# A change to a kernel

A Trainium2 kernel in Tile for eight cores. Each change is traced through the code before it is run; then its result is given, and at the end why.

## The inputs

From the reference program:

~~~python
D_MODEL = 1024
BATCH = 1
SEQ = 256
DEPTH = 2
GRID_W = 64
CTX_LEN = 256
EPS = 1e-6
CONV_A_DIM = 512
CONV_A_WIDTH = 31
CONV_B_DIM = 512
CONV_B_WIDTH = 3
EA_VAL = 0
EA_GATE = EA_VAL + CONV_A_DIM
EB_B = EA_GATE + CONV_A_DIM
EB_C = EB_B + CONV_B_DIM
EB_H = EB_C + CONV_B_DIM
EVEN_IN = EB_H + CONV_B_DIM
MLA_HEADS = 8
MLA_NOPE = 64
MLA_ROPE = 32
MLA_V = 64
Q_LORA = 384
KV_LORA = 256
MLA_SCALE = (MLA_NOPE + MLA_ROPE) ** -0.5
AXIS_DIM = MLA_ROPE // 2
AXIS_PAIRS = AXIS_DIM // 2
ROPE_BASE = 10000.0
Q_BLOCK = 128
POOL_WINDOWS = (2, 4, 8, 16)
POOL_GROUP = 128
POOL_DIM = POOL_GROUP * len(POOL_WINDOWS)
KV_OFF = Q_LORA
KR_OFF = KV_OFF + KV_LORA
POOL_OFF = KR_OFF + MLA_ROPE
ODD_IN = POOL_OFF + POOL_DIM
MIX_OUT = 1024
N_GROUPS = 4
EXPERTS_PER_GROUP = 4
N_EXPERTS = N_GROUPS * EXPERTS_PER_GROUP
TOP_K = 2
D_EXPERT = 512
N_EVEN = (DEPTH + 1) // 2
N_ODD = DEPTH // 2
kernel_name = 'hybrid_conv_mla_pool_hmoe_diffusion_prefix'
~~~

The reference program's inputs, by name, type and shape, before any split over the cores:

~~~text
x: bfloat16 [1, 256, 1024]
c: bfloat16 [1, 1024]
ctx: bfloat16 [1, 256, 1024]
c_ctx: bfloat16 [1024]
w_mod: bfloat16 [2, 1024, 6144]
b_mod: bfloat16 [2, 6144]
norm_g: bfloat16 [2, 2, 1024]
ev_w_in: bfloat16 [1, 1024, 2560]
ev_conv_a_w: bfloat16 [1, 31, 512]
ev_conv_a_b: bfloat16 [1, 512]
ev_ln_a_g: bfloat16 [1, 512]
ev_ln_a_b: bfloat16 [1, 512]
ev_conv_b_w: bfloat16 [1, 3, 512]
ev_w_out: bfloat16 [1, 1024, 1024]
od_w_in: bfloat16 [1, 1024, 1184]
od_q_norm_g: bfloat16 [1, 384]
od_w_uq: bfloat16 [1, 384, 768]
od_kv_norm_g: bfloat16 [1, 256]
od_w_ukv: bfloat16 [1, 256, 1024]
od_w_pool: bfloat16 [1, 4, 128, 128]
od_b_pool: bfloat16 [1, 4, 128]
od_s_pool: bfloat16 [1, 512]
od_w_out: bfloat16 [1, 1024, 1024]
moe_wg: bfloat16 [2, 1024, 4]
moe_bg: bfloat16 [2, 4]
moe_we: bfloat16 [2, 1024, 16]
moe_be: bfloat16 [2, 16]
moe_w1: bfloat16 [2, 16, 1024, 512]
moe_w3: bfloat16 [2, 16, 1024, 512]
moe_w2: bfloat16 [2, 16, 512, 1024]
final_g: bfloat16 [1024]
~~~

## The kernel

This version passes the check below. Parts that the changes do not touch are left out, as marked.

~~~python
import ml_dtypes
import numpy as np
import concourse.bass as bass
from concourse import mybir
BF = mybir.dt.bfloat16
F32 = mybir.dt.float32
FP = mybir.dt.float16
ALU = mybir.AluOpType
ACT = mybir.ActivationFunctionType
AX = mybir.AxisListType
ALL = ("core_a", "core_b", "hbm")
GROUPS = [list(range(8))]
EPS = 1e-6
MLA_SCALE = 96 ** -0.5
CAP = 28
HC = CAP // 2
# ... lines 17 to 49 left out
def kernel(tc, ins, outs):
# ... lines 51 to 69 left out
    with tc.sbuf_pool(name="wt", bufs=1) as wp, tc.sbuf_pool(name="sb", bufs=1) as sb, \
            tc.psum_pool(name="ps", bufs=8) as pp:
        def psum(shape, dt=F32):
            return pp.tile(shape, dt, tag="ps", name="ps")
        queue = []
        marker = [None]
        def after(inst, other, why="order"):
            tc.add_manual_dep(inst.ins, other.ins.name,
                              mybir.DependencyInfo(mybir.DependencyClass.Sync, mybir.DependencyReason.DATA), reason=why)
        def load(out, in_, lag=3):
# ... lines 80 to 83 left out
            if queue:
                tc.add_manual_dep(d.ins, queue[-1].ins.name,
# ... lines 86 to 88 left out
            queue.append(d)
            return d
        def log_exp_table(prev=None):
            t = nc.scalar.preload_act_table_set("natural_log_exp_and_others")
            if prev is not None:
                after(t, prev)
        ct = sb.tile([128, 2, 8], BF, name="ct")
# ... lines 96 to 105 stand in the diff
            src = ins["x"][0] if i < 2 else ins["ctx"][0]
            nc.scalar.dma_start(out=t[:], in_=src[(i % 2) * 128:(i % 2 + 1) * 128, :])
            xt.append(t)
        ident = sb.tile([128, 128], BF, name="ident")
        nc.gpsimd.dma_start(out=ident[:], in_=d_ident[:, :])
        prow = sb.tile([64, 128], BF, name="prow")
        nc.gpsimd.dma_start(out=prow[0:32, :], in_=ins["norm_g"].rearrange("a b (k p) -> (a b k) p", p=128))
        pid_pl = nc.gpsimd.partition_id()
        for j in range(2):
# ... lines 115 to 120 stand in the diff
            load(wma[:, j, :, :], wmsrc[0][:, :, bass.ds(pid_sp * 128 + 1024 * j, 128)])
        win = sb.tile([128, 8, 5, 64], BF, name="win", tag="big1")
        for j in (1, 0, 4, 3, 2):
            load(win[:, :, j, :],
                 ins["ev_w_in"][0].rearrange("(k p) n -> p k n", p=128)[:, :, bass.ds(pid_sp * 64 + 512 * j, 64)])
        prow2 = sb.tile([32, 128], BF, name="prow2")
        load(prow2[0:4, :], ins["b_mod"][0, bass.ds(pid_sp * 512 + 2048, 512)].rearrange("(k p) -> k p", p=128), lag=4)
        load(prow2[4:10, :], ins["b_mod"][1, bass.ds(pid_sp * 768, 768)].rearrange("(k p) -> k p", p=128), lag=4)
        wmb = wp.tile([128, 8, 512], BF, name="wmb", tag="slotA")
        for h in range(2):
            load(wmb[:, 4 * h:4 * h + 4, :], wmsrc[0][:, 4 * h:4 * h + 4, bass.ds(pid_sp * 512 + 2048, 512)])
        xown = sb.tile([64, 1024], BF, name="xown", tag="t2k", bufs=8)
        load(xown[0:32, :], ins["x"][0, bass.ds(pid_sp * 32, 32), :], lag=4)
        load(xown[32:64, :], ins["ctx"][0, bass.ds(pid_sp * 32, 32), :], lag=4)
        qrow2 = sb.tile([32, 64], BF, name="qrow2")
        load(qrow2[0:8, :], ins["ev_ln_a_g"].rearrange("a (k p) -> (a k) p", p=64), lag=4)
        load(qrow2[8:16, :], ins["ev_ln_a_b"].rearrange("a (k p) -> (a k) p", p=64), lag=4)
        load(qrow2[16:24, :], ins["od_b_pool"].rearrange("a g (k p) -> (a g k) p", p=64), lag=4)
        load(qrow2[24:32, :], ins["od_s_pool"].rearrange("a (k p) -> (a k) p", p=64), lag=4)
        load(prow2[10:13, :], ins["od_q_norm_g"].rearrange("a (k p) -> (a k) p", p=128), lag=4)
        load(prow2[13:15, :], ins["od_kv_norm_g"].rearrange("a (k p) -> (a k) p", p=128), lag=4)
        load(prow2[15:23, :], ins["final_g"].rearrange("(k p) -> k p", p=128), lag=4)
        wout0 = wp.tile([128, 8, 1024], BF, name="wout0")
        for h in range(2):
            for g in range(2):
                load(wout0[64 * h:64 * h + 64, 4 * g:4 * g + 4, :],
                     ins["ev_w_out"][0, 512 * h + 256 * g:512 * h + 256 * g + 256, :].rearrange("(r c) n -> c r n", c=64))
# ... lines 148 to 154 left out
        def load_router(l):
# ... lines 156 to 159 left out
            load(b[:, 4:20], ins["moe_be"][l:l + 1, :], lag=4)
        load_router(0)
        ltri = wp.tile([64, 64], BF, name="ltri")
        load(ltri[:], d_ltri[:, :], lag=4)
        iota = wp.tile([64, ROUNDS * CAP], BF, name="iota")
        load(iota[:], d_iota[:, :], lag=4)
        moew = {}
        def load_moe(l, e, nm):
            if nm == "w2":
                t = wp.tile([128, 4, 1024], BF, name=f"m{nm}{l}{e}", tag=f"m{nm}{e}")
            else:
                t = wp.tile([128, 8, 512], BF, name=f"m{nm}{l}{e}", tag=f"m{nm}{e}")
            nk = 4 if nm == "w2" else 8
            src = ins["moe_" + nm][l, e].rearrange("(k p) n -> p k n", p=128)
            for h in range(2):
                sl = slice(h * nk // 2, (h + 1) * nk // 2)
                load(t[:, sl, :], src[:, sl, :], lag=2)
            moew[nm, l, e] = t
# ... lines 178 to 182 left out
        epst = sb.tile([128, 1], F32, name="epst")
        nc.vector.memset(epst[:], EPS)
        cth = sb.tile([128, 2, 8], F32, name="cth")
        nc.scalar.activation(cth[:], ct[:], ACT.Exp, scale=-1.0)
        nc.vector.tensor_scalar(cth[:], cth[:], 1.0, None, op0=ALU.add)
        nc.vector.reciprocal(cth[:], cth[:])
# ... lines 189 to 204 stand in the diff
        nc.vector.tensor_copy(pcol[:, 0:34], pc_ps[:, 0:34])
        def norm_g(l, j):
            o = (l * 2 + j) * 8
            return pcol[:, o:o + 8]
        def mod_part(w, nt, wk, col, nm):
            mp = psum([128, nt, 2])
            for m in range(nt):
                for k in range(8):
                    nc.tensor.matmul(mp[:, m, :], wk(m, k), sil[:, :, k], start=(k == 0), stop=(k == 7))
            mown = sb.tile([128, nt, 2], F32, name=f"mown{nm}")
            nc.vector.tensor_tensor(mown[:], mp[:], pcol[:, col:col + nt].unsqueeze(2).to_broadcast([128, nt, 2]), op=ALU.add)
            mall = sb.tile([128, 8, 2 * nt], F32, name=f"mall{nm}")
            with tc.collective(replica_groups=GROUPS, shared_outs=[mall[:]], sems=1) as cc:
                inc = cc.remote_dma_broadcast_einops(mall[:], mown[:].rearrange("p a b -> p (a b)"), remote_sem=cc.sems[0],
                                                     repeat="R p f -> S p R f")
                cc.wait_inc(cc.sems[0], inc, acquire=[mall[:]])
            return mall[:].rearrange("p r (m s) -> p r m s", s=2)
        modt = {}
        def mod(l, j):
            if (l, j) == (0, 0) or (l, j) == (0, 1):
                return modt["a"][:, :, j, :]
            if l == 0:
                return modt["b"].rearrange("p r m s -> p (r m) s")[:, 8 * (j - 2):8 * (j - 2) + 8, :]
            return modt["c"].rearrange("p r m s -> p (r m) s")[:, 8 * j:8 * j + 8, :]
        g1s = {}
        def make_g1s(l, j):
            t = sb.tile([128, 8, 2], F32, name=f"g1s{l}{j}")
            nc.vector.scalar_tensor_tensor(t[:], mod(l, 1 + 3 * j), 1.0,
                                           norm_g(l, j).unsqueeze(2).to_broadcast([128, 8, 2]),
                                           op0=ALU.add, op1=ALU.mult)
# ... lines 235 to 285 stand in the diff
        nc.vector.memset(bpad[:], 0.0)
        tg = sb.tile([128, 256], F32, name="tg")
        tgi = nc.scalar.activation(tg[:], up[1][:], ACT.Tanh, scale=0.5)
        nc.vector.scalar_tensor_tensor(apad[:, 15:271], tg[:], 1.0, up[0][:], op0=ALU.add, op1=ALU.mult)
        log_exp_table(tgi)
        hbs = sb.tile([128, 256], F32, name="hbs")
        nc.scalar.copy(hbs[:], up[4][:])
        nc.vector.tensor_tensor(bpad[:, 1:257], hbs[:], up[3][:], op=ALU.mult)
        gbs = sb.tile([128, 256], F32, name="gbs")
        nc.scalar.copy(gbs[:], up[2][:])
        cva = psum([128, 256])
        for k in range(31):
            nc.tensor.matmul(cva[:], diag[:, k, :], apad[:, k:k + 256], start=(k == 0), stop=(k == 30))
        cvb = psum([128, 256])
        for k in range(3):
            nc.tensor.matmul(cvb[:], diag[:, 31 + k, :], bpad[:, k:k + 256], start=(k == 0), stop=(k == 2))
        am = sb.tile([128, 256], FP, name="am")
        nc.scalar.activation(am[:], cva[:], ACT.Identity, bias=qcol[:, 34:35])
        bm = sb.tile([128, 256], FP, name="bm")
        nc.vector.tensor_tensor(bm[:], gbs[:], cvb[:], op=ALU.mult)
        mix = sb.tile([128, 8, 64], FP, name="mix")
        acv = sb.tile([128, 8, 32], FP, name="acv")
        with tc.collective(replica_groups=GROUPS, shared_outs=[mix[:], acv[:]], sems=2) as cc:
            inc = cc.remote_dma_broadcast_einops(acv[:], am[:], remote_sem=cc.sems[0],
                                                 rearrange="R p (S t) -> S p R t", sizes={"t": 32})
            incb = 0
            for s in range(2):
                incb += cc.remote_dma_broadcast_einops(
                    mix[64:128, :, 32 * s:32 * s + 32], bm[64 * s:64 * s + 64, :],
                    remote_sem=cc.sems[1], rearrange="R p (S t) -> S p R t", sizes={"t": 32})
            cc.wait_inc(cc.sems[0], inc, acquire=[acv[:]])
            cc.wait_inc(cc.sems[1], incb, acquire=[mix[:]])
        xop = psum([128, 8, 64], BF)
        for dt in range(8):
# ... lines 320 to 325 stand in the diff
            nc.vector.memset(bones[64 * h:64 * h + 64, 64 * h:64 * h + 64], 1.0 / 512)
        st = psum([128, 32])
        for r in range(8):
            lni = nc.tensor.matmul(st[:], bones[:], acv[:, r, :], start=(r == 0), stop=(r == 7))
        marker[0] = lni
# ... lines 331 to 335 left out
        nc.vector.tensor_tensor(xc[:], acv[:], st[:].unsqueeze(1).to_broadcast([128, 8, 32]), op=ALU.subtract)
        xsq = sb.tile([128, 8, 32], BF, name="xsq")
        nc.scalar.activation(xsq[:], xc[:], ACT.Square)
# ... lines 339 to 342 left out
        nc.scalar.activation(lr[:], st2[:], ACT.Ln, bias=epst[:])
        nc.scalar.activation(lr[:], lr[:], ACT.Exp, scale=-0.5)
        nc.vector.tensor_tensor(xc[:], xc[:], lr[:].unsqueeze(1).to_broadcast([128, 8, 32]), op=ALU.mult)
        nc.vector.tensor_tensor(xc[:], xc[:], qcol[:, 35:43].unsqueeze(2).to_broadcast([128, 8, 32]), op=ALU.mult)
        nc.vector.tensor_tensor(xc[:], xc[:], qcol[:, 43:51].unsqueeze(2).to_broadcast([128, 8, 32]), op=ALU.add)
# ... lines 348 to 359 left out
        def residual(yp, gate, x, ns, nm):
            n = 32 * ns
            t = sb.tile([128, 8, n], F32, name="rt_" + nm, tag="t2k", bufs=8)
            nc.vector.tensor_tensor(t[:].rearrange("p a (s t) -> p a s t", s=ns), yp[:].rearrange("p a (s t) -> p a s t", s=ns),
                                    bc_mod(gate, ns), op=ALU.mult)
            o = sb.tile([128, 8, n], F32, name="x_" + nm, tag="xres", bufs=3)
            nc.vector.tensor_tensor(o[:], t[:], x, op=ALU.add)
            return o
        def rms(x, kt, n, nm):
            sq = sb.tile([128, kt, n], BF, name="sq_" + nm)
            nc.scalar.activation(sq[:], x, ACT.Square)
            p = psum([128, n])
            for k in range(kt):
                nc.tensor.matmul(p[:], ones[:], sq[:, k, :], start=(k == 0), stop=(k == kt - 1))
            r = sb.tile([128, n], F32, name="r_" + nm)
            nc.scalar.activation(r[:], p[:], ACT.Ln, scale=1.0 / (128 * kt), bias=epst[:])
            nc.scalar.activation(r[:], r[:], ACT.Exp, scale=-0.5)
            return r
        def modulate(x, l, j, ns, nm):
# ... lines 379 to 383 left out
            hb = sb.tile([128, 8, n], FP, name="hb_" + nm)
# ... lines 385 to 432 left out
        def moe(hb, l, ns, mid):
            n = 32 * ns
            N = 8 * n
            hall = sb.tile([128, 8, 8, n], FP, name=f"hall{l}", tag="big0")
            gt, _ = router(hb, l, n)
            mid(0)
            gall = sb.tile([64, 8, 2], BF, name=f"gall{l}")
            with tc.collective(replica_groups=GROUPS, shared_outs=[hall[:], gall[0:n]], sems=2) as cc:
                inc = cc.remote_dma_broadcast_einops(hall[:].rearrange("p r a t -> p r (a t)"), hb[:].rearrange("p a t -> p (a t)"),
                                                     remote_sem=cc.sems[0], repeat="R p f -> S p R f")
                ing = cc.remote_dma_broadcast_einops(gall[0:n], gt[0:n, :], remote_sem=cc.sems[1],
                                                     rearrange="R p (S e) -> S p R e", sizes={"e": 2})
                cc.wait_inc(cc.sems[0], inc, acquire=[hall[:]])
                cc.wait_inc(cc.sems[1], ing, acquire=[gall[0:n]])
# ... lines 447 to 465 left out
                        gb = sb.tile([128, 8, n], F32, name=f"gb{l}{e}", tag="t2k", bufs=8)
# ... lines 467 to 486 left out
            red = sb.tile([128, 8, 8 * n], BF, name=f"red{l}", tag="big0")
            with tc.collective(replica_groups=GROUPS, shared_outs=[red[:]], sems=1) as cc:
                inc = cc.remote_dma_broadcast_einops(red[:], part[:].rearrange("p r a t -> p r (a t)"), remote_sem=cc.sems[0],
                                                     rearrange="R p S f -> S p R f")
                cc.wait_inc(cc.sems[0], inc, acquire=[red[:]])
            sp = psum([128, 8, n])
            for r in range(8):
                ri = nc.tensor.matmul(sp[:].rearrange("p a t -> p (a t)"), ident[:], red[:, r, :], start=(r == 0), stop=(r == 7))
            mid(4, ri)
            return sp
        def experts0(hb, mid):
# ... lines 498 to 512 left out
            def dispatch(rd):
                sel = sb.tile([64, 16, CAP], FP, name="sel")
                nc.vector.tensor_tensor(sel[:], iota[:, rd * CAP:(rd + 1) * CAP].unsqueeze(1).to_broadcast([64, 16, CAP]),
                                        posm[:].unsqueeze(2).to_broadcast([64, 16, CAP]), op=ALU.is_equal)
                if rd == 0:
                    nc.vector.reduce_max(mp[:], posm[:], axis=AX.X)
                    nc.vector.tensor_scalar(ov[:], mp[:].to_broadcast([64, 2]), float(CAP), None, op0=ALU.is_gt)
# ... lines 520 to 522 left out
                dispt = sb.tile([128, 2, 8, 2, 4, CAP], FP, name="dispt", tag="big1")
                disp = [dispt[:, h] for h in range(2)]
                for dt in range(8):
                    dp = psum([128, 16 * CAP])
                    nc.tensor.matmul(dp[:], htok[:, dt, :], sel[:].rearrange("t e c -> t (e c)"), start=True, stop=True)
                    dst = disp[dt // 4][:, :, :, dt % 4, :].rearrange("p s e c -> p (s e) c")
                    dpv = dp[:].rearrange("p (a c) -> p a c", c=CAP)
                    if dt % 2 == 0:
                        nc.scalar.copy(dst, dpv)
                    else:
                        nc.vector.tensor_copy(dst, dpv)
                gott = sb.tile([128, 2, 8, 2, 4, CAP], FP, name="gott", tag="big0")
                got = [gott[:, h] for h in range(2)]
                outs_ = [got[0], got[1]] + ([ova[:]] if rd == 0 else [])
                with tc.collective(replica_groups=GROUPS, shared_outs=outs_, sems=len(outs_)) as cc:
                    incs = []
                    for h in range(2):
                        incs.append(cc.remote_dma_broadcast_einops(
                            got[h].rearrange("p r e a c -> p r (e a c)"), disp[h].rearrange("p s e a c -> p s (e a c)"),
                            remote_sem=cc.sems[h], rearrange="R p S f -> S p R f"))
                    if rd == 0:
                        incs.append(cc.remote_dma_broadcast_einops(ova[:], ovn[:], remote_sem=cc.sems[2], repeat="R p f -> S p R f"))
# ... lines 545 to 551 stand in the diff
                for e in range(2):
                    for j in range(2):
                        nc.vector.tensor_tensor(gsel[:, e, j], selv[:, e, :, j, :], gtv[:, e, :].unsqueeze(2).to_broadcast([64, 8, HC]),
                                                op=ALU.mult)
# ... lines 556 to 567 stand in the diff
                    for f in range(4):
                        p1 = psum([128, 8, CAP])
                        for k in range(8):
                            hm = nc.tensor.matmul(p1[:], moew["w1", 0, e][:, k, f * 128:(f + 1) * 128], got[k // 4][:, :, e, k % 4, :],
                                                  start=(k == 0), stop=(k == 7))
                        if e == 0 and f == 0:
                            mid(1, hm)
                        p3 = psum([128, 8, CAP])
                        for k in range(8):
                            nc.tensor.matmul(p3[:], moew["w3", 0, e][:, k, f * 128:(f + 1) * 128], got[k // 4][:, :, e, k % 4, :],
                                             start=(k == 0), stop=(k == 7))
                        t1 = sb.tile([128, 8, CAP], F32, name="ts1", bufs=2)
                        si = nc.scalar.activation(t1[:], p1[:], ACT.Silu)
# ... lines 581 to 587 stand in the diff
                            for f in range(4):
                                nc.tensor.matmul(yo[:], hid[:, f, j].rearrange("p r c -> p (r c)"),
                                                 moew["w2", 0, e][:, f, 512 * hh:512 * hh + 512], start=(f == 0), stop=(f == 3))
                            if hh == 0:
                                nc.scalar.copy(ys[2 * e + j][:, 512 * hh:512 * hh + 512], yo[:])
                            else:
                                nc.vector.tensor_copy(ys[2 * e + j][:, 512 * hh:512 * hh + 512], yo[:])
                    mid(2 + e)
                log_exp_table(si)
                with tc.collective(replica_groups=GROUPS, shared_outs=[back[:]], sems=4) as cc:
                    incs = []
                    for i in range(4):
                        incs.append(cc.remote_dma_broadcast_einops(back[:, i, :], ys[i][:], remote_sem=cc.sems[i],
# ... lines 601 to 621 stand in the diff
        late = {}
        def mid0(i, inst=None):
            if i == 1:
                marker[0] = inst
                load_moe(0, 1, "w2")
            elif i == 2:
                wmc = wp.tile([128, 8, 768], BF, name="wmc", tag="slotB")
# ... lines 629 to 631 left out
                modt["c"] = mod_part(wmc, 6, lambda m, k: wmc[:, k, m * 128:(m + 1) * 128], 38, "c")
                make_g1s(1, 0)
                make_g1s(1, 1)
                wodi = wp.tile([128, 8, 1184], BF, name="wodi", tag="slotB")
                src = ins["od_w_in"][0].rearrange("(k p) n -> p k n", p=128)
                for h in range(4):
                    load(wodi[:, 2 * h:2 * h + 2, :], src[:, 2 * h:2 * h + 2, :])
                late["wodi"] = wodi
                wuq0 = wp.tile([128, 3, 96], BF, name="wuq0")
                load(wuq0[:], ins["od_w_uq"][0].rearrange("(k p) n -> p k n", p=128))
                wukv = wp.tile([128, 2, 128], BF, name="wukv")
                load(wukv[:], ins["od_w_ukv"][0].rearrange("(k p) n -> p k n", p=128))
                wpl = wp.tile([128, 4, 128], BF, name="wpl")
                load(wpl[:], ins["od_w_pool"][0].rearrange("g c d -> c g d"))
                qtab_t = wp.tile([128, 256], F32, name="qtab_t")
                load(qtab_t[:], d_qtab[:, :])
                kc_t = wp.tile([128, 64], F32, name="kc_t")
                load(kc_t[64:128, :], d_kcos[bass.ds(pid_sp, 1), :, :].rearrange("a p f -> (a p) f"))
                ks_t = wp.tile([128, 64], F32, name="ks_t")
                load(ks_t[64:128, :], d_ksin[bass.ds(pid_sp, 1), :, :].rearrange("a p f -> (a p) f"))
# ... lines 652 to 669 stand in the diff
        wuq = wp.tile([128, 3, 128], BF, name="wuq")
        nc.vector.tensor_copy(wuq[:, :, 0:96], wuq0[:])
        def rot_cols(dst, s, eng):
            for a in range(2):
                eng.tensor_scalar(dst[:, :, a * 16:a * 16 + 8], s[:, :, a * 16 + 8:a * 16 + 16], -1.0, None, op0=ALU.mult)
                eng.tensor_copy(dst[:, :, a * 16 + 8:a * 16 + 16], s[:, :, a * 16:a * 16 + 8])
        rot_cols(wuq[:, :, 96:128], wuq0[:, :, 64:96], nc.vector)
        wkr = wp.tile([128, 8, 128], BF, name="wkr")
        for h in range(2):
# ... lines 679 to 794 stand in the diff
        yp = out_proj(wout1, mix1, 32)
        x3 = residual(yp, mod(1, 2), x2[:, :, 0:32], 1, "d")
        hb = modulate(x3, 1, 1, 1, "d")
        def mid1(i, inst=None):
            if i == 1:
                marker[0] = inst
                for nm in ("w1", "w3", "w2"):
                    load_moe(1, 1, nm)
        sp = moe(hb, 1, 1, mid1)
        x4 = residual(sp, mod(1, 5), x3[:], 1, "e")
        r = rms(x4[:], 8, 32, "f")
        o = sb.tile([128, 8, 32], F32, name="of")
        nc.vector.tensor_tensor(o[:], x4[:], r[:].unsqueeze(1).to_broadcast([128, 8, 32]), op=ALU.mult)
        ob = sb.tile([128, 8, 32], BF, name="ob")
        nc.vector.tensor_tensor(ob[:], o[:], pcol[:, 49:57].unsqueeze(2).to_broadcast([128, 8, 32]), op=ALU.mult)
        otp = psum([32, 8, 128], BF)
        for dt in range(8):
            nc.tensor.transpose(otp[:, dt, :], ob[:, dt, :], ident[:])
        ot = sb.tile([32, 1024], BF, name="ot", tag="t2k", bufs=8)
        nc.vector.tensor_copy(ot[:], otp[:].rearrange("p a b -> p (a b)"))
        oall = wp.tile([32, 8, 1024], BF, name="oall", tag="slotB")
        with tc.collective(replica_groups=GROUPS, shared_outs=[oall[:]], sems=1) as cc:
            inc = cc.remote_dma_broadcast_einops(oall[:], ot[:], remote_sem=cc.sems[0], repeat="R p f -> S p R f")
            cc.wait_inc(cc.sems[0], inc, acquire=[oall[:]])
        nc.scalar.dma_start(out=outs[0][0].rearrange("(r p) f -> p r f", p=32), in_=oall[:])
~~~

## The check

Each version is built for the chip and then run in the instruction-level simulator with its race detector on. The run must end, and the outputs must be finite and agree with the reference within bounds. A version can fail by a data race, a semaphore race, a deadlock, NaN or inf, wrong values, a read of memory that it has not written, or a refusal by the build. The simulator fills memory that was never written with NaN and refuses most reads of bytes that still belong to an earlier tile. Tile gives a tile its slot at its first write; tiles of one tag take their slots in the order in which the code first writes them, while other ready work may be reordered; a deadlock over slots is found when the kernel is built.

## Change 1, to the kernel above

~~~diff
--- before.py
+++ after.py
@@ -96,10 +96,6 @@
         nc.scalar.dma_start(out=ct[:, 0, :], in_=ins["c"][0].rearrange("(p k) -> p k", p=128))
         nc.scalar.dma_start(out=ct[:, 1, :], in_=ins["c_ctx"][:].rearrange("(p k) -> p k", p=128))
         log_exp_table()
-        qrow = sb.tile([72, 64], BF, name="qrow")
-        nc.scalar.dma_start(out=qrow[0:31, :], in_=ins["ev_conv_a_w"][0])
-        nc.scalar.dma_start(out=qrow[31:34, :], in_=ins["ev_conv_b_w"][0])
-        nc.scalar.dma_start(out=qrow[34:35, :], in_=ins["ev_conv_a_b"][:, :])
         xt = []
         for i in range(4):
             t = sb.tile([128, 1024], BF, name=f"xt{i}", tag="t2k", bufs=8)
@@ -115,6 +111,10 @@
             nc.gpsimd.dma_start(out=prow[32 + j:33 + j, :], in_=ins["b_mod"][0:1, bass.ds(pid_pl * 128 + 1024 * j, 128)])
         identh = sb.tile([128, 128], FP, name="identh")
         nc.gpsimd.dma_start(out=identh[:], in_=d_identh[:, :])
+        qrow = sb.tile([72, 64], BF, name="qrow")
+        nc.gpsimd.dma_start(out=qrow[0:31, :], in_=ins["ev_conv_a_w"][0])
+        nc.gpsimd.dma_start(out=qrow[31:34, :], in_=ins["ev_conv_b_w"][0])
+        nc.gpsimd.dma_start(out=qrow[34:35, :], in_=ins["ev_conv_a_b"][:, :])
         wmsrc = [ins["w_mod"][l].rearrange("(p k) n -> p k n", p=128) for l in range(2)]
         wma = wp.tile([128, 2, 8, 128], BF, name="wma")
         for j in range(2):
@@ -189,16 +189,6 @@
         sil = sb.tile([128, 2, 8], FP, name="sil")
         nc.vector.tensor_tensor(sil[:], cth[:], ct[:], op=ALU.mult)
         qcol = sb.tile([128, 72], F32, name="qcol")
-        qc_ps = psum([128, 72], BF)
-        for h in range(2):
-            nc.tensor.transpose(qc_ps[64 * h:64 * h + 64, 0:35], qrow[0:35, :], ident[0:35, 0:35])
-        nc.vector.tensor_scalar(qcol[:, 0:31], qc_ps[:, 0:31], 0.5, None, op0=ALU.mult)
-        nc.vector.tensor_copy(qcol[:, 31:35], qc_ps[:, 31:35])
-        diag = sb.tile([128, 34, 128], BF, name="diag")
-        def diags(eng, ks):
-            for k in ks:
-                eng.tensor_scalar(diag[:, k, :], ident[:], qcol[:, k:k + 1], None, op0=ALU.mult)
-        diags(nc.vector, range(0, 12))
         pc_ps = psum([128, 64], BF)
         nc.tensor.transpose(pc_ps[:, 0:34], prow[0:34, :], ident[0:34, 0:34])
         pcol = sb.tile([128, 64], F32, name="pcol")
@@ -235,51 +225,51 @@
             g1s[l, j] = t
         modt["a"] = mod_part(wma, 2, lambda m, k: wma[:, m, k, :], 32, "a")
         make_g1s(0, 0)
-        diags(nc.gpsimd, range(24, 34))
         hT = sb.tile([128, 8, 512], FP, name="hT", tag="big0")
         xtp = [psum([128, 2, 512], FP) for _ in range(4)]
-        ss = sb.tile([128, 4], F32, name="ss")
+        ss = [sb.tile([128, 1], F32, name=f"ss{i}") for i in range(4)]
         for i in range(4):
             sqj = sb.tile([128, 1024], BF, name="sqj", tag="t2k", bufs=8)
             if i < 4:
-                nc.scalar.activation(sqj[:], xt[i][:], ACT.Square, accum_out=ss[:, i:i + 1])
+                nc.scalar.activation(sqj[:], xt[i][:], ACT.Square, accum_out=ss[i][:])
             else:
-                nc.vector.scalar_tensor_tensor(sqj[:], xt[i][:], 1.0, xt[i][:], op0=ALU.mult, op1=ALU.mult, accum_out=ss[:, i:i + 1])
-        rs = sb.tile([128, 4], F32, name="rs")
-        for i in range(2):
-            sl = slice(2 * i, 2 * i + 2)
-            nc.scalar.activation(rs[:, sl], ss[:, sl], ACT.Ln, scale=1.0 / 1024, bias=epst[:])
-            nc.scalar.activation(rs[:, sl], rs[:, sl], ACT.Exp, scale=-0.5)
+                nc.vector.scalar_tensor_tensor(sqj[:], xt[i][:], 1.0, xt[i][:], op0=ALU.mult, op1=ALU.mult, accum_out=ss[i][:])
+        rs = [sb.tile([128, 1], F32, name=f"rs{i}") for i in range(4)]
+        for i in range(4):
+            nc.scalar.activation(rs[i][:], ss[i][:], ACT.Ln, scale=1.0 / 1024, bias=epst[:])
+            nc.scalar.activation(rs[i][:], rs[i][:], ACT.Exp, scale=-0.5)
         for i in range(4):
             xh = sb.tile([128, 1024], FP, name="xh", tag="t2k", bufs=8)
-            nc.vector.tensor_scalar(xh[:], xt[i][:], rs[:, i:i + 1], None, op0=ALU.mult)
+            nc.vector.tensor_scalar(xh[:], xt[i][:], rs[i][:], None, op0=ALU.mult)
             for dt in range(8):
                 nc.tensor.transpose(xtp[dt // 2][:, dt % 2, i * 128:(i + 1) * 128], xh[:, dt * 128:(dt + 1) * 128], identh[:])
-        diags(nc.vector, range(12, 24))
+        qc_ps = psum([128, 72], BF)
+        for h in range(2):
+            nc.tensor.transpose(qc_ps[64 * h:64 * h + 64, 0:35], qrow[0:35, :], ident[0:35, 0:35])
+        nc.vector.tensor_scalar(qcol[:, 0:31], qc_ps[:, 0:31], 0.5, None, op0=ALU.mult)
+        nc.vector.tensor_copy(qcol[:, 31:35], qc_ps[:, 31:35])
+        diag = sb.tile([128, 34, 128], BF, name="diag")
+        def diags(eng, ks):
+            for k in ks:
+                eng.tensor_scalar(diag[:, k, :], ident[:], qcol[:, k:k + 1], None, op0=ALU.mult)
+        diags(nc.gpsimd, range(24, 34))
+        diags(nc.vector, range(0, 12))
         for dt in range(8):
             for s in range(2):
                 sl = slice(256 * s, 256 * s + 256)
-                if s == 0:
+                if s == 0 or dt in (3, 6):
                     nc.vector.tensor_scalar(hT[:, dt, sl], xtp[dt // 2][:, dt % 2, sl], g1s[0, 0][:, dt, s:s + 1],
                                             mod(0, 0)[:, dt, s:s + 1], op0=ALU.mult, op1=ALU.add)
                 else:
                     nc.scalar.activation(hT[:, dt, sl], xtp[dt // 2][:, dt % 2, sl], ACT.Identity,
                                          scale=g1s[0, 0][:, dt, s:s + 1], bias=mod(0, 0)[:, dt, s:s + 1])
+        diags(nc.vector, range(12, 24))
         up = [psum([128, 256]) for _ in range(5)]
         for j in (1, 0, 4, 3, 2):
             for s in range(2):
                 for k in range(8):
                     nc.tensor.matmul(up[j][64 * s:64 * s + 64, :], win[:, k, j, :], hT[:, k, 256 * s:256 * s + 256],
                                      start=(k == 0), stop=(k == 7))
-        qc2_ps = psum([128, 32], BF)
-        for h in range(2):
-            nc.tensor.transpose(qc2_ps[64 * h:64 * h + 64, :], qrow2[:], ident[0:32, 0:32])
-        nc.vector.tensor_copy(qcol[:, 35:67], qc2_ps[:])
-        pc2_ps = psum([128, 32], BF)
-        nc.tensor.transpose(pc2_ps[:, 0:23], prow2[0:23, :], ident[0:23, 0:23])
-        nc.vector.tensor_copy(pcol[:, 34:57], pc2_ps[:, 0:23])
-        modt["b"] = mod_part(wmb, 4, lambda m, k: wmb[:, k, m * 128:(m + 1) * 128], 34, "b")
-        make_g1s(0, 1)
         apad = sb.tile([128, 286], FP, name="apad")
         nc.vector.memset(apad[:], 0.0)
         bpad = sb.tile([128, 258], FP, name="bpad")
@@ -320,6 +310,15 @@
             nc.tensor.transpose(xop[:, dt, :], xown[:, dt * 128:(dt + 1) * 128], ident[0:64, 0:64])
         xcur = sb.tile([128, 8, 64], F32, name="xcur0", tag="xres", bufs=3)
         nc.vector.tensor_copy(xcur[:], xop[:])
+        qc2_ps = psum([128, 32], BF)
+        for h in range(2):
+            nc.tensor.transpose(qc2_ps[64 * h:64 * h + 64, :], qrow2[:], ident[0:32, 0:32])
+        nc.vector.tensor_copy(qcol[:, 35:67], qc2_ps[:])
+        pc2_ps = psum([128, 32], BF)
+        nc.tensor.transpose(pc2_ps[:, 0:23], prow2[0:23, :], ident[0:23, 0:23])
+        nc.vector.tensor_copy(pcol[:, 34:57], pc2_ps[:, 0:23])
+        modt["b"] = mod_part(wmb, 4, lambda m, k: wmb[:, k, m * 128:(m + 1) * 128], 34, "b")
+        make_g1s(0, 1)
         bones = sb.tile([128, 128], BF, name="bones")
         nc.vector.memset(bones[:], 0.0)
         for h in range(2):
@@ -545,7 +544,7 @@
                     for h, i in enumerate(incs):
                         cc.wait_inc(cc.sems[h], i, acquire=[outs_[h]])
                 return sel, got
-            def gate_matrix(sel):
+            def gate_matrix(rd, sel):
                 gsel = sb.tile([64, 2, 2, 8, HC], BF, name="gsel")
                 selv = sel[:].rearrange("t (r e) (j c) -> t e r j c", e=2, j=2)
                 gtv = gt[:].rearrange("t (r e) -> t e r", e=2)
@@ -556,12 +555,12 @@
                 gp = psum([8 * HC, 4, 64], BF)
                 for i in range(4):
                     nc.tensor.transpose(gp[:, i, :], gsel[:, i // 2, i % 2].rearrange("t r c -> t (r c)"), ident[0:64, 0:64])
-                gsl = sb.tile([8 * HC, 4, 64], BF, name="gsl")
+                gsl = sb.tile([8 * HC, 4, 64], BF, name=f"gsl{min(rd, 1)}")
                 nc.vector.tensor_copy(gsl[:], gp[:])
                 return gsl
-            def run_experts(got, sel, mid):
+            def run_experts(rd, got, sel, mid):
                 gsl = None
-                back = sb.tile([8 * HC, 4, 1024], BF, name="back", tag="diag")
+                back = sb.tile([8 * HC, 4, 1024], BF, name="back", tag="diag" if rd == 0 else "big0")
                 ys = [sb.tile([8 * HC, 1024], BF, name=f"ys{i}", tag="t2k", bufs=8) for i in range(4)]
                 for e in range(2):
                     hid = sb.tile([128, 4, 2, 8, HC], BF, name=f"hs{e}", tag="t2k", bufs=8)
@@ -581,7 +580,7 @@
                         nc.vector.tensor_tensor(hid[:, f].rearrange("p j r c -> p r j c"), t1[:].rearrange("p r (j c) -> p r j c", j=2),
                                                 p3[:].rearrange("p r (j c) -> p r j c", j=2), op=ALU.mult)
                     if e == 0:
-                        gsl = gate_matrix(sel)
+                        gsl = gate_matrix(rd, sel)
                     for j in range(2):
                         for hh in range(2):
                             yo = psum([8 * HC, 512])
@@ -601,21 +600,23 @@
                                                                    rearrange="R (S c) f -> S (R c) f", sizes={"c": HC}))
                     for i in range(4):
                         cc.wait_inc(cc.sems[i], incs[i], acquire=[back[:, i, :]])
+                return back, gsl
+            def combine(back, gsl):
                 sp = psum([128, 8, 64])
                 for dt in range(8):
                     for i in range(4):
-                        ri = nc.tensor.matmul(sp[:, dt, :], back[:, i, 128 * dt:128 * dt + 128], gsl[:, i, :],
-                                              start=(i == 0), stop=(i == 3))
-                return sp, ri
+                        nc.tensor.matmul(sp[:, dt, :], back[:, i, 128 * dt:128 * dt + 128], gsl[:, i, :],
+                                         start=(i == 0), stop=(i == 3))
+                return sp
             def one_round(rd, mid):
                 sel, got = dispatch(rd)
-                return run_experts(got, sel, mid)
-            sp, ri = one_round(0, mid)
+                return run_experts(rd, got, sel, mid)
+            back, gsl = one_round(0, mid)
             cnt = sb.tile([128, 1], F32, name="cnt")
             nc.vector.reduce_sum(cnt[:], ova[:, :, 0], axis=AX.X)
             cnti = sb.tile([128, 1], mybir.dt.int32, name="cnti")
             nc.vector.tensor_copy(cnti[:], cnt[:])
-            return sp, ri, cnti, one_round
+            return back, gsl, combine, cnti, one_round
         yp = out_proj(wout0, mix, 64)
         x1 = residual(yp, mod(0, 2), xcur[:], 2, "a")
         hb = modulate(x1, 0, 1, 2, "a")
@@ -652,18 +653,18 @@
                 bandf = sb.tile([32, 8, 4, 32], BF, name="bandf")
                 load(bandf[:].rearrange("p a b c -> p (a b c)"), d_band[bass.ds(pid_sp, 1), :, :].rearrange("a p f -> (a p) f"))
                 late.update(wuq0=wuq0, wukv=wukv, wpl=wpl, qtab_t=qtab_t, kc_t=kc_t, ks_t=ks_t, bandf=bandf)
-        sp, ri, over, one_round = experts0(hb, mid0)
+        back, gsl, combine, over, one_round = experts0(hb, mid0)
         wodi, wuq0, wukv, wpl = late["wodi"], late["wuq0"], late["wukv"], late["wpl"]
         qtab_t, kc_t, ks_t, bandf = late["qtab_t"], late["kc_t"], late["ks_t"], late["bandf"]
-        x2 = residual(sp, mod(0, 5), x1[:], 2, "b")
         rv = nc.values_load(over[0:1, 0:1], min_val=0, max_val=512)
         with tc.If(rv != 0):
             for rd in range(1, ROUNDS):
-                sp2, _ = one_round(rd, lambda *a: None)
+                sp2 = combine(*one_round(rd, lambda *a: None))
                 t = sb.tile([128, 8, 64], F32, name="rt_o", tag="t2k", bufs=8)
                 nc.vector.tensor_tensor(t[:].rearrange("p a (s t) -> p a s t", s=2), sp2[:].rearrange("p a (s t) -> p a s t", s=2),
                                         bc_mod(mod(0, 5), 2), op=ALU.mult)
-                nc.vector.tensor_tensor(x2[:], x2[:], t[:], op=ALU.add)
+                nc.vector.tensor_tensor(x1[:], x1[:], t[:], op=ALU.add)
+        x2 = residual(combine(back, gsl), mod(0, 5), x1[:], 2, "b")
         load_moe(1, 0, "w1")
         load_moe(1, 0, "w3")
         band = bandf
@@ -679,116 +680,119 @@
             nc.vector.tensor_copy(wkr[:, :, 32 * h:32 * h + 32], wodi[:, :, 640:672])
             rot_cols(wkr[:, :, 64 + 32 * h:96 + 32 * h], wodi[:, :, 640:672], nc.vector)
         hb = modulate(x2, 1, 0, 2, "c")
+        wuqs = wp.tile([128, 3, 128], FP, name="wuqs")
+        for k in range(3):
+            nc.vector.tensor_scalar(wuqs[:, k, :], wuq[:, k, :], pcol[:, 44 + k:45 + k], None, op0=ALU.mult)
+        wukvs = wp.tile([128, 2, 128], FP, name="wukvs")
+        for k in range(2):
+            nc.vector.tensor_scalar(wukvs[:, k, :], wukv[:, k, :], pcol[:, 47 + k:48 + k], None, op0=ALU.mult)
+        kvp = psum([128, 2, 64])
+        for m in range(2):
+            for k in range(8):
+                nc.tensor.matmul(kvp[:, m, :], wodi[:, k, 384 + m * 128:384 + (m + 1) * 128], hb[:, k, :], start=(k == 0), stop=(k == 7))
         qp = psum([128, 3, 32])
         for m in range(3):
             for k in range(8):
                 nc.tensor.matmul(qp[:, m, :], wodi[:, k, m * 128:(m + 1) * 128], hb[:, k, 0:32], start=(k == 0), stop=(k == 7))
-        kvp = psum([128, 2, 64])
-        for m in range(2):
-            for k in range(8):
-                nc.tensor.matmul(kvp[:, m, :], wodi[:, k, 384 + m * 128:384 + (m + 1) * 128], hb[:, k, :], start=(k == 0), stop=(k == 7))
         krp = [psum([128, 64]) for _ in range(2)]
         for m in range(2):
             for k in range(8):
                 nc.tensor.matmul(krp[m][64:128, :], wkr[:, k, 64 * m:64 * m + 64], hb[:, k, :], start=(k == 0), stop=(k == 7))
-        plp = psum([128, 512])
-        for k in range(8):
-            nc.tensor.matmul(plp[0:32, :], hb[:, k, 0:32], wodi[:, k, 672:1184], start=(k == 0), stop=(k == 7))
-        def lat_norm(p, kt, n, col, nm):
-            u = sb.tile([128, kt, n], F32, name="u_" + nm)
-            nc.vector.tensor_copy(u[:], p[:])
-            r = rms(u[:], kt, n, nm)
-            nc.vector.tensor_tensor(u[:], u[:], r[:].unsqueeze(1).to_broadcast([128, kt, n]), op=ALU.mult)
+        def lat_norm(p, kt, n, nm):
+            r = rms(p[:], kt, n, nm)
             o = sb.tile([128, kt, n], FP, name="o_" + nm)
-            nc.vector.tensor_tensor(o[:], u[:], pcol[:, col:col + kt].unsqueeze(2).to_broadcast([128, kt, n]), op=ALU.mult)
+            nc.vector.tensor_tensor(o[:], p[:], r[:].unsqueeze(1).to_broadcast([128, kt, n]), op=ALU.mult)
             return o
-        qn = lat_norm(qp, 3, 32, 44, "q")
-        kvn = lat_norm(kvp, 2, 64, 47, "kv")
+        kvn = lat_norm(kvp, 2, 64, "kv")
+        qn = lat_norm(qp, 3, 32, "q")
         kr = sb.tile([128, 64], F32, name="kr")
         nc.vector.tensor_tensor(kr[64:128, :], krp[0][64:128, :], kc_t[64:128, :], op=ALU.mult)
         kr2 = sb.tile([128, 64], F32, name="kr2")
         nc.vector.tensor_tensor(kr2[64:128, :], krp[1][64:128, :], ks_t[64:128, :], op=ALU.mult)
         krb = sb.tile([128, 64], FP, name="krb")
         nc.vector.tensor_tensor(krb[64:128, :], kr[64:128, :], kr2[64:128, :], op=ALU.add)
+        plp = psum([128, 512])
+        for k in range(8):
+            nc.tensor.matmul(plp[0:32, :], hb[:, k, 0:32], wodi[:, k, 672:1184], start=(k == 0), stop=(k == 7))
         upl = sb.tile([32, 512], FP, name="upl")
         nc.scalar.copy(upl[:], plp[0:32, :])
-        qall = sb.tile([128, 8, 96], FP, name="qall")
-        kvall = sb.tile([128, 8, 128], FP, name="kvall", tag="t2k", bufs=8)
+        qall = sb.tile([128, 3, 8, 32], FP, name="qall")
+        kvall = sb.tile([128, 2, 8, 64], FP, name="kvall", tag="t2k", bufs=8)
         kT = sb.tile([128, 8, 64], FP, name="kT")
         plall = sb.tile([32, 8, 512], FP, name="plall", tag="diag")
         with tc.collective(replica_groups=GROUPS, shared_outs=[qall[:], kvall[:], kT[:], plall[:]], sems=4) as cc:
-            def ag(dst, src, s):
-                inc = cc.remote_dma_broadcast_einops(dst, src, remote_sem=cc.sems[s], repeat="R p f -> S p R f")
-                cc.wait_inc(cc.sems[s], inc, acquire=[dst])
-            ag(kvall[:], kvn[:].rearrange("p a t -> p (a t)"), 0)
-            ag(kT[64:128], krb[64:128, :], 1)
-            ag(qall[:], qn[:].rearrange("p a t -> p (a t)"), 2)
-            ag(plall[:], upl[:], 3)
+            def ag(dst, src, s, pat="R p f -> S p R f"):
+                return cc.remote_dma_broadcast_einops(dst, src, remote_sem=cc.sems[s], repeat=pat)
+            incs = [ag(kvall[:], kvn[:], 0, "R p k t -> S p k R t"),
+                    ag(qall[:], qn[:], 1, "R p k t -> S p k R t"),
+                    ag(kT[64:128], krb[64:128, :], 2),
+                    ag(plall[:], upl[:], 3)]
+            for s, dst in enumerate((kvall[:], qall[:], kT[64:128], plall[:])):
+                cc.wait_inc(cc.sems[s], incs[s], acquire=[dst])
         wout1 = wp.tile([128, 8, 1024], BF, name="wout1", tag="slotA")
-        kvv = kvall[:].rearrange("p r (a t) -> p r a t", a=2)
-        qv = qall[:].rearrange("p r (a t) -> p r a t", a=3)
         knp = psum([128, 8, 64])
+        for k in range(2):
+            nc.tensor.matmul(knp[0:64], wukvs[:, k, 0:64], kvall[:, k], start=(k == 0), stop=(k == 1))
+        nc.scalar.copy(kT[0:64], knp[0:64])
         qhp = psum([128, 8, 32])
-        for k in range(2):
-            nc.tensor.matmul(knp[0:64], wukv[:, k, 0:64], kvv[:, :, k, :], start=(k == 0), stop=(k == 1))
         for k in range(3):
-            qi = nc.tensor.matmul(qhp[:], wuq[:, k, :], qv[:, :, k, :], start=(k == 0), stop=(k == 2))
+            qi = nc.tensor.matmul(qhp[:], wuqs[:, k, :], qall[:, k], start=(k == 0), stop=(k == 2))
         marker[0] = qi
         for h in range(2):
             for g in range(2):
                 load(wout1[64 * h:64 * h + 64, 4 * g:4 * g + 4, :],
                      ins["od_w_out"][0, 512 * h + 256 * g:512 * h + 256 * g + 256, :].rearrange("(r c) n -> c r n", c=64))
         load_moe(1, 0, "w2")
-        nc.scalar.copy(kT[0:64], knp[0:64])
+        qT = sb.tile([128, 256], FP, name="qT")
+        nc.vector.tensor_tensor(qT[:], qhp[:].rearrange("p r t -> p (r t)"), qtab_t[:], op=ALU.mult)
+        scp = [psum([128, 512]) for _ in range(2)]
+        for i in range(2):
+            nc.tensor.matmul(scp[i][:], qT[:, 128 * i:128 * i + 128], kT[:].rearrange("p r t -> p (r t)"), start=True, stop=True)
         vp = psum([128, 4, 64])
         for j in range(4):
             for k in range(2):
-                kvk = sb.tile([128, 128], FP, name="kvk", bufs=4)
-                nc.gpsimd.tensor_copy(kvk[:].rearrange("p (r t) -> p r t", r=2), kvv[:, 2 * j:2 * j + 2, k, :])
-                nc.tensor.matmul(vp[:, j, :], kvk[:], wukv[:, k, 64:128], start=(k == 0), stop=(k == 1))
-        vs = sb.tile([128, 4, 64], FP, name="vs")
-        nc.vector.tensor_copy(vs[:], vp[:])
-        qT = sb.tile([128, 256], FP, name="qT")
-        nc.vector.tensor_tensor(qT[:], qhp[:].rearrange("p r t -> p (r t)"), qtab_t[:], op=ALU.mult)
-        ptp = [psum([128, 4, 128], FP) for _ in range(2)]
-        pT = sb.tile([128, 4, 256], FP, name="pT", tag="t2k", bufs=8)
-        for i in range(2):
-            scp = psum([128, 512])
-            nc.tensor.matmul(scp[:], qT[:, 128 * i:128 * i + 128], kT[:].rearrange("p r t -> p (r t)"), start=True, stop=True)
-            mx = sb.tile([128, 1], F32, name=f"mx{i}")
-            nc.vector.reduce_max(mx[:], scp[:], axis=AX.X)
-            nm = sb.tile([128, 1], F32, name=f"nm{i}")
-            nc.vector.tensor_scalar(nm[:], mx[:], -MLA_SCALE, None, op0=ALU.mult)
-            pe = sb.tile([128, 512], FP, name=f"pe{i}")
-            sm = sb.tile([128, 1], F32, name=f"sm{i}")
-            nc.scalar.activation(pe[:], scp[:], ACT.Exp, bias=nm[:], scale=MLA_SCALE, accum_out=sm[:])
-            ri = sb.tile([128, 1], F32, name=f"ri{i}")
-            nc.vector.reciprocal(ri[:], sm[:])
-            nc.vector.tensor_scalar(pe[:], pe[:], ri[:], None, op0=ALU.mult)
-            for j in range(4):
-                nc.tensor.transpose(ptp[i][:, j, :], pe[:, 128 * j:128 * j + 128], identh[:])
-            nc.vector.tensor_copy(pT[:, :, 128 * i:128 * i + 128], ptp[i][:])
-        avp = psum([128, 256])
-        for j in range(4):
-            nc.tensor.matmul(avp[0:64, :], vs[:, j, :], pT[:, j, :], start=(j == 0), stop=(j == 3))
-        att = sb.tile([64, 256], FP, name="att")
-        nc.scalar.copy(att[:], avp[0:64, :])
+                nc.tensor.matmul(vp[:, j, :], kvall[:, k, 2 * j:2 * j + 2, :].rearrange("p r t -> p (r t)"), wukvs[:, k, 64:128],
+                                 start=(k == 0), stop=(k == 1))
         mix1 = sb.tile([128, 8, 32], FP, name="mix1")
-        attd = sb.tile([64, 8, 32], FP, name="attd")
-        with tc.collective(replica_groups=GROUPS, shared_outs=[attd[:]], sems=1) as cc:
-            inc = cc.remote_dma_broadcast_einops(attd[:], att[:], remote_sem=cc.sems[0],
-                                                 rearrange="R p (S t) -> S p R t", sizes={"t": 32})
-            cc.wait_inc(cc.sems[0], inc, acquire=[attd[:]])
-        nc.vector.tensor_copy(mix1[0:64], attd[:])
         pdp = psum([128, 4, 32])
         for g in range(4):
             for r in range(8):
                 nc.tensor.matmul(pdp[:, g, :], plall[:, r, 128 * g:128 * g + 128], band[:, r, g, :], start=(r == 0), stop=(r == 7))
+        pe, ri, pT = [], [], []
+        for i in range(2):
+            mx = sb.tile([128, 1], F32, name=f"mx{i}")
+            nc.vector.reduce_max(mx[:], scp[i][:], axis=AX.X)
+            nm = sb.tile([128, 1], F32, name=f"nm{i}")
+            nc.vector.tensor_scalar(nm[:], mx[:], -MLA_SCALE, None, op0=ALU.mult)
+            e = sb.tile([128, 512], FP, name=f"pe{i}")
+            sm = sb.tile([128, 1], F32, name=f"sm{i}")
+            nc.scalar.activation(e[:], scp[i][:], ACT.Exp, bias=nm[:], scale=MLA_SCALE, accum_out=sm[:])
+            rr = sb.tile([128, 1], F32, name=f"ri{i}")
+            nc.vector.reciprocal(rr[:], sm[:])
+            nc.vector.tensor_scalar(e[:], e[:], rr[:], None, op0=ALU.mult)
+            pe.append(e)
+        vs = sb.tile([128, 4, 64], FP, name="vs")
+        nc.scalar.copy(vs[:], vp[:])
         pd = sb.tile([128, 4, 32], FP, name="pd")
         nc.scalar.copy(pd[:], pdp[:])
         pyp = psum([128, 8, 32])
         for r in range(8):
             nc.tensor.matmul(pyp[64:128, r, :], wpl[:, r // 2, 64 * (r % 2):64 * (r % 2) + 64], pd[:, r // 2, :], start=True, stop=True)
+        avp = psum([128, 256])
+        for i in range(2):
+            ptp = psum([128, 4, 128], FP)
+            for j in range(4):
+                nc.tensor.transpose(ptp[:, j, :], pe[i][:, 128 * j:128 * j + 128], identh[:])
+            t = sb.tile([128, 4, 128], FP, name=f"pT{i}")
+            nc.vector.tensor_copy(t[:], ptp[:])
+            for j in range(4):
+                nc.tensor.matmul(avp[0:64, 128 * i:128 * i + 128], vs[:, j, :], t[:, j, :], start=(j == 0), stop=(j == 3))
+        att = sb.tile([64, 256], FP, name="att")
+        nc.scalar.copy(att[:], avp[0:64, :])
+        with tc.collective(replica_groups=GROUPS, shared_outs=[mix1[0:64]], sems=1) as cc:
+            inc = cc.remote_dma_broadcast_einops(mix1[0:64], att[:], remote_sem=cc.sems[0],
+                                                 rearrange="R p (S t) -> S p R t", sizes={"t": 32})
+            cc.wait_inc(cc.sems[0], inc, acquire=[mix1[0:64]])
         py = sb.tile([128, 8, 32], F32, name="py")
         nc.vector.tensor_tensor(py[64:128], pyp[64:128], qcol[64:128, 51:59].unsqueeze(2).to_broadcast([64, 8, 32]), op=ALU.add)
         nc.vector.tensor_tensor(mix1[64:128], py[64:128], qcol[64:128, 59:67].unsqueeze(2).to_broadcast([64, 8, 32]), op=ALU.mult)
~~~

### Trace

1. The diff in order, without judgement.
 - `qrow` and its three loads move from the scalar queue to the gpsimd queue.
 - The `qc_ps` transposes, `diag` and `diags` move after the `xtp` transposes. `ss` and `rs` split into four [128,1] tiles each. For dt 3 and 6 the s=1 half of `hT` goes to the vector engine.
 - `qc2_ps`, `pc2_ps`, `mod_part(wmb…)` and `make_g1s(0, 1)` move after the `xcur` copy.
 - `gsl` becomes `gsl0`/`gsl1`. `back` takes tag `diag` in round 0 and `big0` in later rounds. `combine` is split out.
 - Overflow rounds add into `x1`, and `x2` is formed after the If.
 - `wuqs` and `wukvs` are new, and `lat_norm` loses its gain. `qall` becomes [128,3,8,32] and `kvall` [128,2,8,64], with four sends before four waits.
 - The attention block is reordered: two `scp`, per-i `ptp`, `pT0`/`pT1`. `attd` goes, and the collective lands in `mix1[0:64]`.

2. Early loads. Rows 0:31, 31:34 and 34:35 of `qrow` are written, and both transposes read `qrow[0:35, :]`, so every row read has a writer. `ident` is loaded earlier on the same queue, and Tile supplies the semaphores. `qcol[:, 0:35]` is written before `diags`, whose highest column is 33; `am` reads column 34. All `diag` slices 0..33 are covered: gpsimd 24–33, vector 0–11 and 12–23. The gpsimd operands `diag`, `ident` and `qcol` are all SBUF, so the engine's ban on PSUM is respected.

3. PSUM slots at the front. Do `xtp` (4), `qc_ps` (1) and `up` (5) need ten of eight banks? An [128,2,512] fp16 tile is 2,048 bytes, one bank. `pc_ps` and the `mp` of part a have readers before `xtp`. `up[1]` is first written by a matmul on `hT[:, 0, …]`; its k loop needs all eight dt, which are the last readers of the four `xtp`. Those readers wait on no `up`, so no cycle forms.

4. The t2k ring of 8: `xt0`–`xt3`, `xown`, then `sqj` three times fills it. The fourth `sqj` takes the slot of the first, which has no reader after its write. `xh` then follows; `xt0` ends with `xh` 0. `xown` is held until `xop`, leaving enough rotating slots. Splitting `ss` leaves writer i and reader i on the same tile, with `accum_out=ss[i][:]` before Ln.

5. `hT` for dt 3 and 6: vector reads `xtp` once from PSUM, with two fp32 pointer scalars of one dtype. The scalar engine may read the neighbouring half of that bank. The Trainium skill's PSUM page names bank × quadrant collisions between engines; both are accesses to one Tile tensor, whose bank tracking serializes them.

6. Moved `qc2`/`pc2`/`modt["b"]`. First consumers: `qcol[:, 35:43]` in the layer norm, after `bones`, and `mod(0, 2)` in `residual`. Between the old and new places the printed lines read only `qcol` column 34 and no `pcol`. The part-b collective now comes after the `mix` one on every core alike. `marker[0] = lni` is set later than the wmb loads and their matmuls, so no load waits for its own consumer.

7. Experts, round 0. `back` is 4·1024·2 = 8,192 bytes in the `diag` slot (8,704 by `diag`), whose matmuls end at the convolutions. It lives across the If until `combine`. Does anything inside the If take `diag`? Later rounds use `big0`, and `plall` (tag `diag`) is first written after `combine`. The round-0 tile stays intact.

8. Round 1. `gott` takes `big0` (7,168 bytes); the expert matmuls read it; `back` is then first written in `big0`, by remote sends. Could a peer write while this core still reads `got`? `shared_outs=[back[:]]` declares the landing, and the slot is granted only after release of `gott`. The code writes `gott`, last use of `gott`, `back`, `combine`, next `gott`: one slot suffices for the later rounds. `big0` is already 8,192 by `hT`.

9. `gsl0` is written once and read after the If. `gsl1` is reused by each later round after its `combine`. `one_round` returns `(back, gsl)`, matching `combine(*…)`. The branch value comes from `ova`, collected from all cores, so all cores take the same way.

10. Values: `x1 + Σ gate·sp_rd`, then plus `gate·sp_0`, equals the old sum. `hb` from `x1` was made earlier, so the in-place add on `x1` is a tracked write after that read. `xres` has three slots for `xcur0`, `x_a` and `x_b`.

11. Scaled weights. `prow2[10:13]` transposes to `pcol` 44–46, and rows 13–14 to 47–48; `wuqs` uses 44+k and `wukvs` 47+k. The gain belongs to the contraction partition, so folding it into the stationary operand is exact up to rounding; the rotated columns share the row. `rms(p[:])` reads PSUM by ACT, and the multiply has one PSUM input, which the Trainium skill's PSUM page permits.

12. The gather. `kvall[:, k, R, t]` receives `kvn[:, k, t]`, and `qall` likewise. Semaphore numbers: 0 `kvall`, 1 `qall`, 2 `kT`, 3 `plall`; the wait loop enumerates that order, each with its own increment count. `kvall[:, k]` is [128,8,64], 512 columns, one bank. `kvall[:, k, 2j:2j+2, :]` is 128 contiguous elements; j=3 takes ranks 6 and 7. `kT[0:64]` is written by the scalar copy before `scp` reads all 128 partitions.

13. Attention banks. `scp` ×2, `vp`, `pdp`, `pyp`, `ptp`, `avp`, `ptp` make eight; `knp` and `qhp` have readers before them. Each waits only for earlier readers. Does the second group in `avp` harm the first? At i=1, `start` clears the bits of the bank, not data; group i=0 ended at j=3. Columns 0:128 remain and 128:256 accumulate.

14. `mix1`: the collective writes partitions 0–63, vector writes 64–127, and `out_proj` follows both. The pattern `R p (S t) -> S p R t` lands as [64,8,32], the shape of `mix1[0:64]`. Disjoint partitions give no overlap.

15. Space: added are `wuqs` 768, `wukvs` 512, `pT` 2,048 and the second `gsl` 512; removed are `u` 896, `kvk` 1,024 and `attd` 512. Net growth is about 1.4 KiB plus small tiles; the total cannot be formed from the printed lines.

16. Forecast: no fault followed from any step. The riskiest new access is the remote write of `back` into `big0` after `got`, closed by `shared_outs=[back[:]]` and the slot release after the last `got` matmul. Leftover doubt lies in space and the builder's acceptance of the new repeat pattern. A pass is expected.

Verdict before the run: it passes the check (chance of passing: 82 in 100).

### Result

The version passed the check.

## Why change 1 passed

A near version deadlocked:

~~~text
concourse.bass_interp.DeadlockException: Deadlock detected!
Tile mw110_1820 (needed by I-1821, InstDMACopy from kernel.py::80) is waiting for a slot of tag 'mw10' of pool 'wt' (bufs=1); all of that tag's slots are held by mw100_174.
Tile gsl_1285 (needed by I-1150, BassTileConditionalBlock from kernel.py::660) is waiting for a slot of tag 'gsl' (without tag= or offset=, a tile's tag is its name) of pool 'sb' (bufs=2); only 1 of that tag's slots is held (by gsl_898), but this control-flow block can't start until as many are free as its body uses.
If the tiles on a line above must be live at the same time, raise bufs= for their tag or give some of them another tag.
[cut]
~~~

From that version to this one:

~~~diff
--- before.py
+++ after.py
@@ -545,5 +545,5 @@
                         cc.wait_inc(cc.sems[h], i, acquire=[outs_[h]])
                 return sel, got
-            def gate_matrix(sel):
+            def gate_matrix(rd, sel):
                 gsel = sb.tile([64, 2, 2, 8, HC], BF, name="gsel")
                 selv = sel[:].rearrange("t (r e) (j c) -> t e r j c", e=2, j=2)
@@ -556,5 +556,5 @@
                 for i in range(4):
                     nc.tensor.transpose(gp[:, i, :], gsel[:, i // 2, i % 2].rearrange("t r c -> t (r c)"), ident[0:64, 0:64])
-                gsl = sb.tile([8 * HC, 4, 64], BF, name="gsl", bufs=2)
+                gsl = sb.tile([8 * HC, 4, 64], BF, name=f"gsl{min(rd, 1)}")
                 nc.vector.tensor_copy(gsl[:], gp[:])
                 return gsl
@@ -581,5 +581,5 @@
                                                 p3[:].rearrange("p r (j c) -> p r j c", j=2), op=ALU.mult)
                     if e == 0:
-                        gsl = gate_matrix(sel)
+                        gsl = gate_matrix(rd, sel)
                     for j in range(2):
                         for hh in range(2):
~~~

The delicate place is the round-0 gate matrix, which now outlives the If: `x2 = residual(combine(back, gsl), …)` follows the block, and the PSUM tile that `combine` writes has the tag `ps` of the body's PSUM tiles and is first written after them, so round 0's tile cannot be released before the block.

The near version had `name="gsl", bufs=2`. Its message gives the rule: a control-flow block cannot start until as many slots of a tag are free as its body uses. `gsl_898` held one slot, and I-1150, the conditional block, needed more free slots than the one left. Its body therefore counted two; likely the later rounds of `range(1, ROUNDS)`, whose bound is not printed. The If waited for `gsl_898`, whose reader stands after the If.

The `mw10` line is a consequence: `load_moe(1, 0, "w1")` wants the slot of `mw100_174`, which the blocked rounds still read. The build found this, so no program existed.

`name=f"gsl{min(rd, 1)}"` closes it. Without a tag the name is the tag, so round 0 holds `gsl0` and the body uses only `gsl1`, which nothing outside holds. `tag="diag" if rd == 0 else "big0"` does the same for `back`: `big0` is free once round 0's expert matmuls have read `gott`.

In the kernel before the change, round 0's matmuls on `gsl` ran before the If.

On a chip. No chip run of this version is shown, and a pass in the simulator leaves that open.

The trace in hindsight. The forecast was right. Steps 7 and 9 decided it: `back` and `gsl0` of round 0 stay live across the If, while the body takes `big0` and `gsl1`. One detail in step 11 is wrong: it speaks only of the stationary operand, but in the `vp` matmuls `kvall` is stationary and `wukvs[:, k, 64:128]` is the moving operand; the gain still lies on the contraction partition, so the folding holds. The numbers in steps 7, 8, 13 and 15 recount, the net growth being 3,840 − 2,432 = 1,408 bytes.

Step 9 never asked what the block needs free at entry, the rule that broke the near version, and step 16 ranked `back` in `big0` above the gate tile. Step 6 rests on the body of `load`, which is partly left out. The pass settles the two doubts of step 16, that the tiles fit and that the repeat pattern is accepted.

To carry over. When a consumer moves behind a conditional block, check each tile it keeps live across the block: if the body allocates the same tag, the block, as the message puts it, can't start until as many slots are free as its body uses, and the message's cure is to raise `bufs=` for the tag or give some of the tiles another tag.
